# A change to a kernel

A Trainium2 kernel in raw Bass for eight cores. Each change is traced through the code before it is run; then its result is given, and at the end why.

## The inputs

From the reference program:

~~~python
D_MODEL = 1024
BATCH = 8
SEQ = 4096
DEPTH = 4
POOL_WIDTH = D_MODEL // 2
POOL_WINDOWS = (2, 4, 8, 16)
N_POOL_GROUPS = 4
POOL_GROUP = POOL_WIDTH // N_POOL_GROUPS
POOL_MAX_WINDOW = 16
CONV_WIDTH = D_MODEL // 2
CONV_KERNEL = 31
LRU_WIDTH = D_MODEL
LRU_HEADS = 4
LRU_BLOCK = LRU_WIDTH // LRU_HEADS
LRU_CONV = 4
LRU_C = 8.0
N_BRANCHES = 3
IN_WIDTH = 2 * POOL_WIDTH + 3 * CONV_WIDTH + 2 * LRU_WIDTH + N_BRANCHES * D_MODEL
EPS = 1e-6
kernel_name = "hybrid_pool_conv_rglru_gated_trunk"
def setup_inputs(seed: int = 0) -> dict:
    key = jax.random.key(seed)
    ks = jax.random.split(key, 24)
    f32 = jnp.float32
    def nrm(k, shape, fan_in):
        return jax.random.normal(k, shape, f32) * (fan_in ** -0.5)
    def small(k, shape, s=0.01):
        return jax.random.normal(k, shape, f32) * s
    a0 = jax.random.uniform(ks[17], (DEPTH, LRU_WIDTH), f32, 0.9, 0.999)
    sig = a0 ** (1.0 / LRU_C)
    lru_lambda = jnp.log(sig) - jnp.log1p(-sig)
    return {
        "x": jax.random.normal(ks[0], (BATCH, SEQ, D_MODEL), f32),
        "norm_pre": 1.0 + small(ks[1], (DEPTH, D_MODEL), 0.05),
        "w_in": nrm(ks[2], (DEPTH, D_MODEL, IN_WIDTH), D_MODEL),
        "pool_w": nrm(ks[3], (DEPTH, N_POOL_GROUPS, POOL_GROUP, POOL_GROUP), POOL_GROUP),
        "pool_scale": 1.0 + small(ks[4], (DEPTH, POOL_WIDTH), 0.05),
        "w_pool_out": nrm(ks[5], (DEPTH, POOL_WIDTH, D_MODEL), POOL_WIDTH),
        "conv_dw": nrm(ks[6], (DEPTH, CONV_KERNEL, CONV_WIDTH), CONV_KERNEL),
        "conv_b": small(ks[7], (DEPTH, CONV_WIDTH)),
        "conv_ln_g": 1.0 + small(ks[8], (DEPTH, CONV_WIDTH), 0.05),
        "conv_ln_b": small(ks[9], (DEPTH, CONV_WIDTH)),
        "w_conv_out": nrm(ks[10], (DEPTH, CONV_WIDTH, D_MODEL), CONV_WIDTH),
        "lru_conv_w": nrm(ks[11], (DEPTH, LRU_CONV, LRU_WIDTH), LRU_CONV),
        "lru_conv_b": small(ks[12], (DEPTH, LRU_WIDTH)),
        "lru_wa": nrm(ks[13], (DEPTH, LRU_HEADS, LRU_BLOCK, LRU_BLOCK), LRU_BLOCK),
        "lru_ba": small(ks[14], (DEPTH, LRU_WIDTH)),
        "lru_wx": nrm(ks[15], (DEPTH, LRU_HEADS, LRU_BLOCK, LRU_BLOCK), LRU_BLOCK),
        "lru_bx": small(ks[16], (DEPTH, LRU_WIDTH)),
        "lru_lambda": lru_lambda,
        "w_lru_out": nrm(ks[18], (DEPTH, LRU_WIDTH, D_MODEL), LRU_WIDTH),
        "w_out": nrm(ks[19], (DEPTH, D_MODEL, D_MODEL), D_MODEL),
        "norm_post": 1.0 + small(ks[20], (DEPTH, D_MODEL), 0.05),
    }
~~~

## The kernel

This version passes the check below. Parts that the changes do not touch are left out, as marked.

~~~python
import numpy as np
import concourse.bass as bass
import concourse.mybir as mybir
from concourse.bass_utils import run_bass_kernel_spmd
F32 = mybir.dt.float32
F32R = mybir.dt.float32r
BF16 = mybir.dt.bfloat16
AF = mybir.ActivationFunctionType
ALU = mybir.AluOpType
D = 1024
SEQ = 4096
DEPTH = 4
T = 512
NKT = 8
INW = 7680
EPS = 1e-6
NVL = 132
NCONST = 1952
NPH = 4
NG = 16
NSH = 9
HIST = 8
CH = 4096
RING = 5
NSQ = 5
NBF = 6
NCF = 2
NPK = 23
PK_USED = [CH] * 15 + [512, CH, CH, CH, CH, CH, CH, CH]
NSC = 27
SC_USED = PK_USED + [CH] * 4
SETS = {AF.Silu: (1,), AF.Tanh: (1, 2), AF.Exp: (3, 2), AF.Ln: (3,)}
class Op:
    __slots__ = ("eng", "fn", "deps", "order", "sig", "val", "dma_key", "uid", "cost", "lat", "table",
                 "succ", "left", "ready", "due")
    def __init__(self, eng, fn, dma_key=None, uid=0, cost=0.3, lat=0.0, table=()):
        self.eng = eng
        self.fn = fn
# ... lines 39 to 44 left out
        self.cost = cost
        self.lat = lat
        self.table = table
        self.succ = []
        self.left = 0
        self.ready = 0.0
        self.due = 1e18
class Prog:
    ENGS = ("pe", "act", "dve", "pool", "sp")
# ... lines 54 to 59 left out
    def _dep(self, op, prod, raw):
# ... lines 61 to 67 left out
        if prod not in op.deps:
            op.deps.append(prod)
    def add(self, eng, fn, reads=(), writes=(), dma_key=None, cost=0.3, lat=0.0, table=()):
        self.n += 1
        op = Op(eng, fn, dma_key, self.n, cost, lat, table)
        for k in reads:
            b = self.bufs.setdefault(k, {"w": [], "r": []})
            for w in b["w"]:
                self._dep(op, w, True)
        for k in writes:
            b = self.bufs.setdefault(k, {"w": [], "r": []})
            for w in b["w"]:
                self._dep(op, w, False)
            for r in b["r"]:
                self._dep(op, r, False)
        for k in reads:
            self.bufs[k]["r"].append(op)
        for k in writes:
            b = self.bufs[k]
            b["w"] = [op]
            b["r"] = []
        self.all.append(op)
        return op
    def arrange(self):
# ... lines 92 to 108 left out
        table = 0
        dma_free = 0.0
        for o in self.all:
            if o.left == 0:
                wait[o.eng].append(o)
        done = 0
        self.span = 0.0
        while done < len(self.all):
            best, at = None, 1e18
            for e in self.ENGS:
                if wait[e]:
                    x = max(free[e], min(o.ready for o in wait[e]))
                    if x < at:
                        best, at = e, x
            assert best is not None, "no order"
            ready = [o for o in wait[best] if o.ready <= at + 1e-9]
            if best == "act":
                o = min(ready, key=lambda o: (o.due + (6.0 if o.table and table not in o.table else 0.0), o.uid))
# ... lines 127 to 143 left out
            for s in o.succ:
                s.ready = max(s.ready, at + cost if s.eng == best == "pe" else end + (0.15 if s.eng != best else 0.07))
                s.left -= 1
                if s.left == 0:
                    wait[s.eng].append(s)
    def emit(self, nc, sems, final_waits):
        for e in self.ENGS:
# ... lines 151 to 158 left out
        engs = {"pe": "tensor", "act": "scalar", "dve": "vector", "pool": "gpsimd", "sp": "sync"}
        def run(ename):
            def body(eng):
                waited = {}
                for op in self.ops[ename]:
                    need = {}
                    for d in op.deps:
                        key = d.dma_key if d.dma_key is not None else d.eng
                        need[key] = max(need.get(key, 0), d.val)
                    for key, val in need.items():
                        if waited.get(key, 0) >= val:
                            continue
                        eng.wait_ge(sems[key], val)
                        waited[key] = val
                    ins = op.fn(eng)
                    if op.dma_key is not None:
                        ins.then_inc(sems[op.dma_key], 16)
                    elif op.sig:
                        ins.then_inc(sems[ename], 1)
                if ename == "sp":
                    for key in final_waits:
                        if key in self.dma_cnt:
                            eng.wait_ge(sems[key], self.dma_cnt[key])
            return body
        with nc.Block() as block:
# ... lines 184 to 186 left out
def build_nc(n_tiles=SEQ // T, depth=DEPTH, debug=False):
    ntok = n_tiles * T
    nc = bass.Bass("TRN2", target_bir_lowering=False, dynamic_dma_scratch_size=1024)
    xT = nc.dram_tensor("xT", [NKT, 128, ntok], F32, kind="ExternalInput").ap()
    wpk = nc.dram_tensor("wpk", [depth, NPK, 128, CH], F32, kind="ExternalInput").ap()
    vecs_d = nc.dram_tensor("vecs", [128, DEPTH * NVL], F32, kind="ExternalInput").ap()
    cst_d = nc.dram_tensor("cst", [128, NCONST], F32, kind="ExternalInput").ap()
    oT = nc.dram_tensor("oT", [NKT, 128, ntok], F32, kind="ExternalOutput").ap()
    wsc = nc.dram_tensor("wsc", [depth, NSC, 128, CH], BF16, kind="Internal").ap()
    xsc = nc.dram_tensor("xsc", [NKT, 128, ntok], F32, kind="Internal").ap()
    P = Prog()
    import contextlib
    es = contextlib.ExitStack()
    with es:
        def sb(name, shape, dt):
            return es.enter_context(nc.sbuf_tensor(name, shape, dt))
        X = sb("X", [128, 2, NKT, T], F32)
        H = sb("H", [128, 2, NKT, T], BF16)
        UP = sb("UP", [128, 4, T], BF16)
        UC = sb("UC", [128, 4, T], BF16)
        UL = sb("UL", [128, 8, T], BF16)
        MB = sb("MB", [128, 8, T], BF16)
        M = sb("M", [128, 8, T], F32)
        RSTD = sb("RSTD", [128, 2, T], F32)
        PTOKS = sb("PTOKS", [128, T], BF16)
        HST = sb("HST", [128, 8], F32)
        C = sb("C", [128, 4, NPH, 128], BF16)
        CP = sb("CP", [128, NG, HIST + 128], BF16)
        SIL = MB[:, 0:4, :].rearrange("p f (g n) -> p f g n", g=4)
        M8 = sb("M8", [128, NG, NPH, 32], BF16)
        TAP = sb("TAP", [128, NG * NSH * NPH], BF16)
        EB = sb("EB", [128, 32], BF16)
        BONES = sb("BONES", [128, 128], F32R)
        R = sb("R", [128, 8, T + 4], BF16)
        FP = sb("FP", [128, 12, T], F32)
        FS = sb("FS", [128, 2, T], F32)
        PT = sb("PT", [128, 4, T], BF16)
        BP = sb("BP", [128, NBF, T], BF16)
        RNG = sb("RNG", [128, RING, CH], BF16)
        VEC = sb("VEC", [128, DEPTH * NVL], F32)
        DV = sb("DV", [128, DEPTH * 40], F32)
        TMPV = sb("TMPV", [128, 4 * 32], F32)
        ONES = sb("ONES", [128, 128], F32R)
        EPSD = sb("EPSD", [128, 4], F32)
        SQ = sb("SQ", [128, NSQ, T], F32R)
        LNA = sb("LNA", [128, 4, T], F32R)
        CF = sb("CF", [128, NCF, T], F32)
        BAND = sb("BAND", [128, 12, 128], BF16)
        PS = es.enter_context(nc.psum_tensor("PS", [128, 8, T], F32))
        dma_keys = (["xi0", "xi1", "xo0", "xo1", "vec", "cst", "cst1", "cst3", "tap", "cn", "pw"] + [f"xf{i}" for i in range(NKT)] + [f"xl{i}" for i in range(NKT)] + [f"cp{i}" for i in range(4)] + [f"wb{i}" for i in range(RING)]
                    + [f"ring{i}" for i in range(RING)] + [f"rc{i}" for i in range(RING)] + [f"wc{i}" for i in range(4)])
        sems = {k: es.enter_context(nc.semaphore(k)) for k in ["pe", "act", "dve", "pool", "sp"] + dma_keys}
        rot = {"b": 0, "p": 0, "c": 0, "q": 0, "wc": 0}
        def turn(kind, n):
            i = rot[kind] % n
            rot[kind] += 1
            return i
        def btile():
            i = turn("b", NBF)
            return BP[:, i, :], f"BP{i}"
        def qtile():
            i = turn("q", NSQ)
            return SQ[:, i, :], f"SQ{i}"
        def pbank():
            i = turn("p", 7)
            return PS[:, i, :], f"PS{i}"
        def mm(out, lhsT, rhs, start, stop, reads, writes, n=512):
            return P.add("pe", lambda e: e.matmul(out, lhsT, rhs, start=start, stop=stop), reads, writes,
                         cost=0.0025 + n * 0.00042, lat=0.2)
        def act(out, in_, func, reads, writes, bias=None, scale=None, n=512):
            kw = {}
            if bias is not None:
                kw["bias"] = bias
            if scale is not None:
                kw["scale"] = scale
            return P.add("act", lambda e: e.activation(out, in_, func, **kw), reads, writes,
                         cost=0.06 + n * 0.00086, lat=0.2, table=SETS.get(func, ()))
        def vcost(eng, n):
            return 0.1 + n * 0.0011 if eng == "dve" else 0.2 + n * 0.0021
        def tt(eng, out, in0, in1, op, reads, writes, n=512):
            return P.add(eng, lambda e: e.tensor_tensor(out, in0, in1, op), reads, writes, cost=vcost(eng, n), lat=0.1)
        def ts(eng, out, in0, s1, op0, reads, writes, s2=None, op1=None, n=512):
            if op1 is None:
                return P.add(eng, lambda e: e.tensor_scalar(out, in0, s1, None, op0), reads, writes, cost=vcost(eng, n), lat=0.1)
            return P.add(eng, lambda e: e.tensor_scalar(out, in0, s1, s2, op0, op1), reads, writes, cost=vcost(eng, n), lat=0.1)
        def stt(out, in0, scalar, in1, op0, op1, reads, writes, n=512):
            return P.add("dve", lambda e: e.scalar_tensor_tensor(out, in0, scalar, in1, op0, op1), reads, writes,
                         cost=vcost("dve", n), lat=0.1)
        def cp(eng, out, in_, reads, writes, n=512):
            return P.add(eng, lambda e: e.tensor_copy(out, in_), reads, writes, cost=vcost(eng, n), lat=0.1)
        def dma(out, in_, key, reads, writes, eng="sp", mb=1.0):
            return P.add(eng, lambda e: e.dma_start(out=out, in_=in_), reads, writes, dma_key=key,
                         cost=1.0 if eng == "pool" else 0.1, lat=3.5 * mb)
        dma(VEC[:], vecs_d[:, :], "vec", [], ["VEC"], mb=0.4)
        dma(BAND[:].rearrange("p a b -> p (a b)"), cst_d[:, 256:1792], "cst1", [], ["BAND"], eng="pool", mb=0.5)
        dma(EB[:], cst_d[:, 1792:1824], "cst3", [], ["EB"], eng="pool", mb=0.1)
        P.add("dve", lambda e: e.memset(FS[:, 0, 0:128], 1.0), [], ["FS0"], cost=0.2)
        cp("dve", ONES[:], FS[:, 0, 0:128], ["FS0"], ["ONES"], n=128)
        P.add("dve", lambda e: e.memset(FS[:, 1, 0:128], 0.0), [], ["FS1"])
        for q in range(NPH):
            P.add("dve", lambda e, q=q: e.memset(FS[q * 32:(q + 1) * 32, 1, q * 32:(q + 1) * 32], 1.0), [], ["FS1"])
        cp("dve", BONES[:], FS[:, 1, 0:128], ["FS1"], ["BONES"], n=128)
        P.add("pool", lambda e: e.memset(EPSD[:, 0:1], float(D * EPS)), [], ["EPSD"])
# ... lines 290 to 292 left out
        EPSH = sb("EPSH", [128, 1], F32)
# ... lines 294 to 314 left out
        def taps(l):
            dma(TAP[:], wpk[l, 15, :, 512:512 + NG * NSH * NPH], "tap", [], ["TAP"], eng="pool", mb=0.3)
        def last_shift(l):
            tt("dve", M8[:].rearrange("p g q f -> p (g q) f"), EB[:].unsqueeze(1).broadcast_to([128, 64, 32]),
               TAP[:, 512:576].unsqueeze(2).broadcast_to([128, 64, 32]), ALU.mult, ["EB", "TAP"], ["M8"], n=2048)
        nslot = [0]
        def next_chunk(l, t, c):
# ... lines 322 to 343 left out
            return RNG[:, s, :], key
        def fold(l):
            wt, wtk = RNG[:, nslot[0] % RING, :], f"RNG{nslot[0] % RING}"
            dma(wt, wpk[l, 0], f"rc{nslot[0] % RING}", [], [wtk], eng="pool", mb=2)
            nslot[0] += 1
            s = nslot[0] % RING
            out, ok = RNG[:, s, :], f"RNG{s}"
            nslot[0] += 1
            pw, pwk = btile()
            dma(pw, wpk[l, 15, :, 0:512], "pw", [], [pwk], eng="pool", mb=0.3)
            for kt in range(NKT):
                ps, pk = pbank()
                for g in range(4):
                    mm(ps[:, g * 128:(g + 1) * 128], wt[:, g * 1024 + kt * 128:g * 1024 + (kt + 1) * 128], pw[:, g * 128:(g + 1) * 128],
                       True, True, [wtk, pwk], [pk], n=128)
                act(out[:, kt * 512:(kt + 1) * 512], ps, AF.Copy, [pk], [ok])
            dma(wsc[l, 0], out, f"wb{s}", [ok], [f"WSC{l}_0"])
            return out, ok
        def cast_weights(l, c, when):
            used = SC_USED[c]
            q = turn("wc", 4)
            dma(wsc[l, c, :, 0:used], wpk[l, c, :, 0:used], f"wc{q}", [when], [f"WSC{l}_{c}", f"WCQ{q}"], eng="pool",
                mb=3 * used / 4096.0)
        SUMB = (PS[:, 7, :], "PS7")
        class NormSum:
            def __init__(self):
                self.n = 0
                self.tiles = []
                self.ready = []
            def add(self, src, reads):
                a, k = qtile()
                act(a, src, AF.Square, reads, [k])
                self.tiles.append((a, k))
                self.n += 1
                if self.n % 2 == 0:
                    self.join(self.n // 2 - 1, 2)
                if self.n % 4 == 0:
                    self.ready.append(self.tiles.pop())
            def join(self, i, n):
                (a, ak), (b, bk) = self.tiles[-2:]
                tt("pool", b, a.bitcast(F32), b.bitcast(F32), ALU.add, [ak, bk], [bk])
                self.tiles.pop(-2)
                if self.n % 4 == 0:
                    (a, ak), (b, bk) = self.tiles[-2:]
                    tt("pool", b, a.bitcast(F32), b.bitcast(F32), ALU.add, [ak, bk], [bk])
                    self.tiles.pop(-2)
            def step(self, i):
                a, k = self.ready[i]
                mm(SUMB[0], ONES[:], a, i == 0, i == NKT // 4 - 1, ["ONES", k], [SUMB[1]])
        def colsum(tiles, ones, onek):
            ps, pk = pbank()
            for i, (a, k) in enumerate(tiles):
                mm(ps, ones[:], a, i == 0, i == len(tiles) - 1, [onek, k], [pk])
            return ps, pk
        def rsqrt_of(out, ok, ps, pk, eps):
            act(out, ps, AF.Ln, [pk, "EPSD"], [ok], bias=eps)
            act(out, out, AF.Exp, [ok], [ok], scale=-0.5)
        def proj(w, wk, ncol, src, srck, nk=NKT):
            ps, pk = pbank()
            for kt in range(nk):
                mm(ps, w[:, kt, ncol:ncol + 128], src[:, kt, :], kt == 0, kt == nk - 1, [srck(kt), wk], [pk])
            return ps, pk
        class Tile:
            def __init__(self, l, t):
# ... lines 408 to 413 left out
                self.Hs = H[:, self.par]
            def vcol(self, off, i=0):
                return VEC[:, self.vb + off + i:self.vb + off + i + 1]
            def dcol(self, off, i=0):
                return DV[:, self.db + off + i:self.db + off + i + 1]
            def xk(self, i):
                return f"X{self.par}_{i}"
            def hk(self, i):
                return f"H{self.par}_{i}"
            def chunk(self, c, nk=NKT):
                w, wk = next_chunk(self.l, self.t, c)
                return w[:, 0:nk * (SC_USED[c] // nk)].rearrange("p (k f) -> p k f", k=nk), wk
            def hproj(self, w, wk, ncol):
                return proj(w, wk, ncol, self.Hs, self.hk)
            def load(self):
                src = xT if self.l == 0 else xsc
                if self.l == self.t == 0:
                    for k in range(NKT):
                        dma(self.Xs[:, k, :], src[k, :, self.tok], f"xf{k}", [], [self.xk(k)], mb=0.25)
                    return
                dma(self.Xs, src[:, :, self.tok].rearrange("k p t -> p k t"), f"xi{self.par}",
                    [f"XD{self.t}"], [self.xk(k) for k in range(NKT)], mb=2)
            def front(self):
                ns = NormSum()
                for kt in range(NKT):
                    ns.add(self.Xs[:, kt, :], [self.xk(kt)])
                yield
                ns.step(0)
                yield
                ns.step(1)
                ps, pk = SUMB
                rs = RSTD[:, 0, :]
                rsqrt_of(rs, "RS0", ps, pk, EPSD[:, 0:1])
                for kt in range(NKT):
                    stt(self.Hs[:, kt, :], self.Xs[:, kt, :], self.dcol(0, kt), rs, ALU.mult, ALU.mult,
                        [self.xk(kt), f"DVh{self.l}", "RS0"], [self.hk(kt)])
            def glu(self):
                allcp = [f"CP{p}_{g}" for p in range(4) for g in range(4)]
                if self.t == 0:
                    P.add("pool", lambda e: e.memset(CP[:, :, 0:HIST], 0.0), [], allcp)
                else:
                    cp("pool", CP[:, :, 0:HIST], CP[:, :, 128:128 + HIST], allcp, allcp, n=NG * HIST)
                w2, k2 = self.chunk(2)
                w3, k3 = self.chunk(3)
                for ft in range(4):
                    psv, pkv = self.hproj(w2, k2, ft * 128)
                    psg, pkg = self.hproj(w3, k3, ft * 128)
                    f, fk = FS[:, ft % 2, :], f"FS{ft % 2}"
                    f3 = f.rearrange("p (q n) -> p q n", q=NPH)
                    act(f3, psg.rearrange("p (n q) -> p q n", q=NPH), AF.Tanh, [pkg], [fk], scale=0.5)
                    stt(C[:, ft], f3, 1.0, psv.rearrange("p (n q) -> p q n", q=NPH), ALU.add, ALU.mult, [pkv, fk], [f"C{ft}"])
                for g4 in range(4):
                    for p in range(NPH):
                        dma(CP[p * 32:(p + 1) * 32, g4:NG:4, HIST:HIST + 128], C[g4 * 32:(g4 + 1) * 32, :, p, :], f"cp{g4}",
                            [f"C{f}" for f in range(4)], [f"CP{p}_{g4}"], mb=0.03)
            def rval(self):
                if self.t == 0:
                    P.add("pool", lambda e: e.memset(R[:, :, 0:3], 0.0), [], [f"R{f}" for f in range(8)])
                    P.add("pool", lambda e: e.memset(HST[:], 0.0), [], [f"HST{f}" for f in range(8)])
                else:
                    cp("pool", R[:, :, 0:3], R[:, :, T:T + 3], [f"R{f}" for f in range(8)], [f"R{f}" for f in range(8)], n=24)
                for half in range(2):
                    w, wk = self.chunk(5 + half)
                    for f4 in range(4):
                        ft = half * 4 + f4
                        ps, pk = self.hproj(w, wk, f4 * 128)
                        act(R[:, ft, 3:3 + T], ps, AF.Copy, [pk], [f"R{ft}"])
                        yield
            def pval(self):
                w, wk = fold(0) if self.l == self.t == 0 else next_chunk(self.l, self.t, 0)
                w = w.rearrange("p (k f) -> p k f", k=NKT)
                if self.t > 0:
                    cp("pool", PTOKS[:], PT[:, 3, :], ["PT3"], ["PTOKS"])
                for t4 in range(4):
                    ps, pk = pbank()
                    for kt in range(NKT):
                        mm(ps, self.Hs[:, kt, t4 * 128:(t4 + 1) * 128], w[:, kt, :], kt == 0, kt == NKT - 1,
                           [self.hk(kt), wk], [pk])
                    act(PT[:, t4, :], ps, AF.Copy, [pk], [f"PT{t4}"])
            def gate(self, c, dst, name, base=0):
                w, wk = self.chunk(c)
                for f in range(4):
                    ps, pk = self.hproj(w, wk, f * 128)
                    act(dst[:, base + f, :], ps, AF.Silu, [pk], [f"{name}{base + f}"])
# ... lines 498 to 509 left out
            def conv(self, ft):
                w, wk0 = next_chunk(self.l, self.t, 23 + ft)
                ps, pk = pbank()
                for g4 in range(4):
                    g = ft * 4 + g4
                    for m in range(NSH):
                        wm, wk = (w[:, (g4 * 8 + m) * 128:(g4 * 8 + m + 1) * 128], wk0) if m < 8 else (
                            M8[:, g].rearrange("p q f -> p (q f)"), "M8")
                        mm(ps[:, g4 * 128:(g4 + 1) * 128], wm, CP[:, g, HIST - m:HIST - m + 128], m == 0, m == NSH - 1,
                           [f"CP{p}_{g4}" for p in range(4)] + [wk], [pk], n=128)
                cb = VEC[:, self.vb + 20 + ft * 4:self.vb + 24 + ft * 4].unsqueeze(2).broadcast_to([128, 4, 128])
                tt("dve", LNA[:, ft, :].rearrange("p (g n) -> p g n", g=4), ps.rearrange("p (g n) -> p g n", g=4), cb, ALU.add,
                   [pk, "VEC"], [f"LNA{ft}"])
            def lnorm(self):
                csq = []
                for ft in range(4):
                    a2, a2k = qtile()
                    act(a2, LNA[:, ft, :].bitcast(F32), AF.Square, [f"LNA{ft}"], [a2k])
                    csq.append((a2, a2k))
                psm, pkm = colsum([(LNA[:, ft, :], f"LNA{ft}") for ft in range(4)], BONES, "BONES")
                pss, pks = colsum(csq, BONES, "BONES")
                s1, s2 = FS[:, 0, 256:384], FS[:, 1, 256:384]
                for ps, pk, i, s in ((psm, pkm, 0, s1), (pss, pks, 1, s2)):
                    act(FS[:, i, 0:256], ps[:, 0:256], AF.Copy, [pk], [f"FS{i}"], n=256)
                    tt("dve", FS[:, i, 0:256], FS[:, i, 0:256], ps[:, 256:512], ALU.add, [pk, f"FS{i}"], [f"FS{i}"], n=256)
                    tt("dve", s, FS[:, i, 0:128], FS[:, i, 128:256], ALU.add, [f"FS{i}"], [f"FS{i}"], n=128)
                q = FS[:, 1, 384:512]
                tt("dve", q, s1, s1, ALU.mult, ["FS0"], ["FS1"], n=128)
                stt(s2, s2, 512.0, q, ALU.mult, ALU.subtract, ["FS1"], ["FS1"], n=128)
                act(s2, s2, AF.Ln, ["FS1", "EPSD"], ["FS1"], bias=EPSD[:, 1:2], scale=1.0 / (512.0 * 512.0), n=128)
                act(s2, s2, AF.Exp, ["FS1"], ["FS1"], scale=-0.5, n=128)
                for ft in range(4):
                    x = LNA[:, ft, :].bitcast(F32).rearrange("p (g n) -> p g n", g=4)
                    a, ak = M[:, 4 + ft, :].rearrange("p (g n) -> p g n", g=4), f"M{4 + ft}"
                    stt(a, s1.unsqueeze(1).broadcast_to([128, 4, 128]), -1.0 / 512.0, x, ALU.mult, ALU.add,
                        [f"LNA{ft}", "FS0"], [ak])
                    tt("dve", a, a, s2.unsqueeze(1).broadcast_to([128, 4, 128]), ALU.mult, [ak, "FS1"], [ak])
                    for g4 in range(4):
                        g = ft * 4 + g4
                        act(SIL[:, ft, g4, :], a[:, g4, :], AF.Silu, [ak, "VEC"] + ([f"MB{ft}"] if g4 else []),
                            [f"SIL{g}"] + ([] if g4 else [f"MB{ft}"]), bias=self.vcol(52, g), scale=self.vcol(36, g), n=128)
                for g4 in range(4):
                    for q in range(NPH):
                        dma(C[g4 * 32:(g4 + 1) * 32, :, q, :], SIL[q * 32:(q + 1) * 32, :, g4, :], "cn",
                            [f"SIL{f * 4 + g4}" for f in range(4)] + [f"MB{f}" for f in range(4)], [f"CN{q}_{g4}"], mb=0.03)
                for ft in range(4):
                    tt("pool", UC[:, ft, :].rearrange("p (n q) -> p n q", q=NPH), C[:, ft].rearrange("p q n -> p n q"),
                       UC[:, ft, :].rearrange("p (n q) -> p n q", q=NPH), ALU.mult,
                       [f"CN{q}_{g4}" for q in range(4) for g4 in range(4)] + [f"C{ft}", f"UC{ft}"], [f"UC{ft}"])
            def lfp(self, hd, k):
                i = (hd % 2) * 6 + k
                return FP[:, i, :], f"FP{i}"
            def lru_weights(self):
                wax, self.waxk = next_chunk(self.l, self.t, 16)
                self.wav = wax[:, 0:2048].rearrange("p (h k f) -> p h k f", h=4, k=2)
                self.wxv = wax[:, 2048:4096].rearrange("p (h k f) -> p h k f", h=4, k=2)
            def lru_conv(self, hd):
                xcb = []
                for f2 in range(2):
                    ft = hd * 2 + f2
                    a, ak = self.lfp(hd, f2)
                    for k in range(4):
                        wk = self.vcol(100 + ft * 4 + k)
                        if k == 0:
                            ts("dve", a, R[:, ft, 0:T], wk, ALU.mult, [f"R{ft}", "VEC"], [ak], s2=self.vcol(68, ft), op1=ALU.add)
                        else:
                            stt(a, R[:, ft, k:k + T], wk, a, ALU.mult, ALU.add, [f"R{ft}", "VEC", ak], [ak])
                    b, bk = btile()
                    act(b, a, AF.Copy, [ak], [bk])
                    xcb.append((b, bk))
                self.xcb[hd] = xcb
            def lru_gates(self, hd):
                xcb = self.xcb[hd]
                for f2 in range(2):
                    ft = hd * 2 + f2
                    psr, pkr = pbank()
                    for k2 in range(2):
                        mm(psr, self.wav[:, hd, k2, f2 * 128:(f2 + 1) * 128], xcb[k2][0], k2 == 0, k2 == 1,
                           [xcb[k2][1], self.waxk], [pkr])
                    psi, pki = pbank()
                    for k2 in range(2):
                        mm(psi, self.wxv[:, hd, k2, f2 * 128:(f2 + 1) * 128], xcb[k2][0], k2 == 0, k2 == 1,
                           [xcb[k2][1], self.waxk], [pki])
                    rg, rgk = self.lfp(hd, 2 + f2)
                    ig, igk = self.lfp(hd, 4 + f2)
                    act(rg, psr, AF.Tanh, [pkr, f"DVl{self.l}"], [rgk], bias=self.dcol(24, ft), scale=0.5)
                    act(ig, psi, AF.Tanh, [pki, f"DVl{self.l}"], [igk], bias=self.dcol(32, ft), scale=0.5)
            def lru_scan(self, hd):
                for f2 in range(2):
                    ft = hd * 2 + f2
                    xc, xck = self.lfp(hd, f2)
                    av, avk = self.lfp(hd, 2 + f2)
                    ig, igk = self.lfp(hd, 4 + f2)
                    act(av, av, AF.Exp, [avk, f"DVl{self.l}"], [avk], scale=self.dcol(16, ft), bias=self.dcol(16, ft))
                    stt(xc, ig, 1.0, xc, ALU.add, ALU.mult, [igk, xck], [xck])
                    stt(ig, av, float(1.0 - 2.0 ** -24), av, ALU.min, ALU.mult, [avk], [igk])
                    act(ig, ig, AF.Ln, [igk, "EPSD"], [igk], bias=EPSD[:, 2:3], scale=-1.0)
                    act(ig, ig, AF.Exp, [igk, "EPSH"], [igk], bias=EPSH[:], scale=0.5)
                    tt("dve", xc, xc, ig, ALU.mult, [xck, igk], [xck])
                    P.add("dve", lambda e, av=av, xc=xc, ig=ig, ini=HST[:, ft:ft + 1]: e.tensor_tensor_scan(
                        ig, av, xc, ini, ALU.mult, ALU.add), [avk, xck, f"HST{ft}"], [igk], cost=1.3, lat=0.1)
                    cp("pool", HST[:, ft:ft + 1], ig[:, T - 1:T], [igk], [f"HST{ft}"], n=1)
                    tt("pool", UL[:, ft, :], ig, UL[:, ft, :], ALU.mult, [igk, f"UL{ft}"], [f"UL{ft}"])
            def merge(self, bi):
                wy, wg, U, nk, uname = [(17, (9, 10), UP, 4, "UP"), (18, (11, 12), UC, 4, "UC"),
                                        ((19, 20), (13, 14), UL, 8, "UL")][bi]
                for half in range(2):
                    g, gk = self.chunk(wg[half])
                    if bi < 2 and half == 0:
                        y, yk = self.chunk(wy, nk)
                    if bi == 2:
                        y, yk = self.chunk(wy[half], nk)
                    for j4 in range(4):
                        j = half * 4 + j4
                        psg, pkg = self.hproj(g, gk, j4 * 128)
                        psy, pky = proj(y, yk, j4 * 128 if bi == 2 else j * 128, U, lambda kt: f"{uname}{kt}", nk)
                        ci = turn("c", NCF)
                        f, fk = CF[:, ci, :], f"CF{ci}"
                        act(f, psg, AF.Tanh, [pkg], [fk], scale=0.5)
                        if bi == 0:
                            stt(M[:, j, :], f, 1.0, psy, ALU.add, ALU.mult, [pky, fk], [f"M{j}"])
                        else:
                            stt(f, f, 1.0, psy, ALU.add, ALU.mult, [pky, fk], [fk])
                            if bi == 1:
                                tt("pool", M[:, j, :], M[:, j, :], f, ALU.add, [f"M{j}", fk], [f"M{j}"])
                            else:
                                tt("pool", MB[:, j, :], M[:, j, :], f, ALU.add, [f"M{j}", fk], [f"MB{j}"])
                        yield
            def wout(self):
                ns = NormSum()
                for half in range(2):
                    w, wk = self.chunk(21 + half)
                    for j4 in range(4):
                        j = half * 4 + j4
                        ps, pk = proj(w, wk, j4 * 128, MB, lambda kt: f"MB{kt}")
                        act(M[:, j, :], ps, AF.Copy, [pk], [f"M{j}"])
                        ns.add(ps, [pk])
                        if j == 7:
                            ns.step(0)
                yield
                yield
                yield
                ns.step(1)
                rs = RSTD[:, 1, :]
                rsqrt_of(rs, "RS1", SUMB[0], SUMB[1], EPSD[:, 3:4])
                for j in range(NKT):
                    stt(M[:, j, :], M[:, j, :], self.dcol(8, j), rs, ALU.mult, ALU.mult, [f"M{j}", f"DVp{self.l}", "RS1"], [f"M{j}"])
                    tt("dve" if j % 2 == 0 else "pool", self.Xs[:, j, :], self.Xs[:, j, :], M[:, j, :], ALU.add,
                       [self.xk(j), f"M{j}"], [self.xk(j)])
                dst = oT if self.l == depth - 1 else xsc
                if self is seq[-1]:
                    for j in range(NKT):
                        dma(dst[j, :, self.tok], self.Xs[:, j, :], f"xl{j}", [self.xk(j)], [f"XL{j}"], mb=0.25)
                    return
                dma(dst[:, :, self.tok].rearrange("k p t -> p k t"), self.Xs, f"xo{self.par}",
                    [self.xk(k) for k in range(NKT)], [f"XD{self.t}"], mb=2)
        def run(steps):
            for _ in steps:
                pass
        seq = [Tile(l, t) for l in range(depth) for t in range(n_tiles)]
# ... lines 670 to 673 left out
        for n, cur in enumerate(seq):
            nxt = seq[n + 1] if n + 1 < len(seq) else None
            casts = []
            if cur.l + 1 < depth:
                casts = [c for c in range(1, NPK) if c != 15 and (2 + c % (n_tiles - 2) if cur.l == 0 else c % n_tiles) == cur.t]
            def some_casts(n, when):
                for c in casts[:n]:
                    cast_weights(cur.l + 1, c, when)
                del casts[:n]
            some_casts(1, cur.hk(0))
            if cur.t == min(1, n_tiles - 1) and cur.l + 1 < depth:
                taps(cur.l + 1)
            if cur.t == 0:
                last_shift(cur.l)
            if n:
                cur.glu()
            if cur.t == min(6, n_tiles - 1) and cur.l + 1 < depth:
                fold(cur.l + 1)
            tail = seq[n - 1].wout() if n else iter(())
            next(tail, None)
            for _ in cur.rval():
                next(tail, None)
            run(tail)
            if not n:
                cur.glu()
            cur.lru_conv(0)
            cur.lru_conv(1)
            if n:
                cur.conv(0)
            cur.pval()
            if not n:
                cur.conv(0)
            some_casts(1, "R7")
            cur.conv(1)
            cur.gate(7, UL, "UL", 0)
            cur.lru_weights()
            cur.lru_gates(0)
            cur.lru_scan(0)
            cur.gate(1, UP, "UP")
            cur.lru_gates(1)
            cur.lru_scan(1)
            cur.lru_conv(2)
            cur.lru_conv(3)
            cur.conv(2)
            cur.band()
            cur.gate(4, UC, "UC")
            cur.conv(3)
            cur.gate(8, UL, "UL", 4)
            some_casts(9, "C3")
            cur.lnorm()
            cur.lru_weights()
            cur.lru_gates(2)
            cur.lru_scan(2)
            if nxt is not None:
                nxt.load()
            for j, _ in enumerate(cur.merge(0)):
                if j == 3:
                    cur.lru_gates(3)
                    cur.lru_scan(3)
            fr = nxt.front() if nxt is not None else iter(())
            next(fr, None)
            for j, _ in enumerate(cur.merge(1)):
                if j >= 6:
                    next(fr, None)
            for j, _ in enumerate(cur.merge(2)):
                if j == 3:
                    run(fr)
        run(seq[-1].wout())
        P.arrange()
        P.emit(nc, sems, dma_keys)
    return nc
def _band_consts():
    cst = np.zeros((128, NCONST), np.float32)
    cst[:, 0:128] = np.eye(128, dtype=np.float32)
    cst[:, 128:256] = 1.0
# ... lines 749 to 760 left out
    cst[:, 1792:1824] = 0.5 * np.tile(np.eye(32, dtype=np.float32), (4, 1))
    cst[:, 1824:1952] = np.kron(np.eye(4), np.ones((32, 32)))
    return cst
def _pack(inputs, depth):
# ... lines 765 to 768 left out
    def kmaj(w):
        K, N = w.shape
# ... lines 771 to 773 left out
    for l in range(depth):
# ... lines 775 to 792 left out
        for off, name in ((20, "conv_b"), (36, "conv_ln_g"), (52, "conv_ln_b")):
            vecs[:, vb + off:vb + off + NG] = np.tile(f(name)[l].reshape(NG, 32).T, (NPH, 1))
# ... lines 795 to 801 left out
        tap = np.zeros((NPH, 32, NG, NSH * NPH), np.float32)
        for p in range(NPH):
            tap[p, :, :, p:p + 31] = lag
        tap = tap.reshape(128, NG, NSH * NPH)
        wpk[l, 15, :, 512:1024] = tap[:, :, 0:32].reshape(128, 512)
        wpk[l, 15, :, 1024:1088] = tap[:, :, 32:36].reshape(128, 64)
    return wpk, vecs
def run(inputs, n_tiles=SEQ // T, depth=DEPTH, n_cores=8, trace=False, debug=False):
    x = np.asarray(inputs["x"], dtype=np.float32)
    ntok = n_tiles * T
    wpk, vecs = _pack(inputs, depth)
    cst = _band_consts()
    nc = build_nc(n_tiles, depth, debug)
    in_maps = []
    for b in range(n_cores):
        xT = np.ascontiguousarray(x[b, :ntok, :].T).reshape(NKT, 128, ntok)
        in_maps.append({"xT": xT, "wpk": wpk, "vecs": vecs, "cst": cst})
    res = run_bass_kernel_spmd(nc, in_maps, core_ids=list(range(n_cores)), trace=trace)
    out = np.stack([r["oT"].reshape(D, ntok).T for r in res.results], axis=0)
    return out, res
def kernel(**inputs):
    out, _ = run(inputs)
    return np.ascontiguousarray(out.astype(np.float32))
~~~

## The check

Each version is built for the chip and then run in the instruction-level simulator with its race detector on. The run must end, and the outputs must be finite and agree with the reference within bounds. A version can fail by a data race, a semaphore race, a deadlock, NaN or inf, wrong values, a read of memory that it has not written, or a refusal by the build. The simulator fills memory that was never written with NaN and refuses most reads of bytes that still belong to an earlier tile. The race detector takes semaphore waits and drains, with what follows from them, as order. Queue order serves between TensorE's matmuls and transposes, except in the row-tile case below; on another engine it does not order a compute instruction's write after an earlier compute instruction's read, whatever the distance. It also counts as data races, when nothing orders them, two engines on one PSUM bank and 32-partition quadrant, reads included; two matmuls from different row tiles of one tiling mode into one bank and quadrant; and two Pool instructions in which different Q7 cores both read or both write the same 16 partitions, the cores being counted from each operand's start partition. A wait on an engine's compute instruction covers its earlier compute instructions. Most reads of SBUF or PSUM bytes last written under another tensor's name are refused, padding included.

## Change 1, to the kernel above

~~~diff
--- before.py
+++ after.py
@@ -259,24 +259,27 @@
                 kw["bias"] = bias
             if scale is not None:
                 kw["scale"] = scale
+            ptrs = int(bias is not None and not isinstance(bias, float)) + int(scale is not None and not isinstance(scale, float))
             return P.add("act", lambda e: e.activation(out, in_, func, **kw), reads, writes,
-                         cost=0.06 + n * 0.00086, lat=0.2, table=SETS.get(func, ()))
-        def vcost(eng, n):
-            return 0.1 + n * 0.0011 if eng == "dve" else 0.2 + n * 0.0021
+                         cost=0.08 + n * 0.00086 + 0.1 * ptrs, lat=0.2, table=SETS.get(func, ()))
+        def vcost(eng, n, reads):
+            if eng == "pool":
+                return 0.2 + n * 0.0025
+            return 0.1 + n * (0.00115 if any(r.startswith("PS") for r in reads) else 0.0014)
         def tt(eng, out, in0, in1, op, reads, writes, n=512):
-            return P.add(eng, lambda e: e.tensor_tensor(out, in0, in1, op), reads, writes, cost=vcost(eng, n), lat=0.1)
+            return P.add(eng, lambda e: e.tensor_tensor(out, in0, in1, op), reads, writes, cost=vcost(eng, n, reads), lat=0.1)
         def ts(eng, out, in0, s1, op0, reads, writes, s2=None, op1=None, n=512):
             if op1 is None:
-                return P.add(eng, lambda e: e.tensor_scalar(out, in0, s1, None, op0), reads, writes, cost=vcost(eng, n), lat=0.1)
-            return P.add(eng, lambda e: e.tensor_scalar(out, in0, s1, s2, op0, op1), reads, writes, cost=vcost(eng, n), lat=0.1)
+                return P.add(eng, lambda e: e.tensor_scalar(out, in0, s1, None, op0), reads, writes, cost=vcost(eng, n, reads), lat=0.1)
+            return P.add(eng, lambda e: e.tensor_scalar(out, in0, s1, s2, op0, op1), reads, writes, cost=vcost(eng, n, reads), lat=0.1)
         def stt(out, in0, scalar, in1, op0, op1, reads, writes, n=512):
             return P.add("dve", lambda e: e.scalar_tensor_tensor(out, in0, scalar, in1, op0, op1), reads, writes,
-                         cost=vcost("dve", n), lat=0.1)
+                         cost=vcost("dve", n, reads), lat=0.1)
         def cp(eng, out, in_, reads, writes, n=512):
-            return P.add(eng, lambda e: e.tensor_copy(out, in_), reads, writes, cost=vcost(eng, n), lat=0.1)
+            return P.add(eng, lambda e: e.tensor_copy(out, in_), reads, writes, cost=vcost(eng, n, reads), lat=0.1)
         def dma(out, in_, key, reads, writes, eng="sp", mb=1.0):
             return P.add(eng, lambda e: e.dma_start(out=out, in_=in_), reads, writes, dma_key=key,
-                         cost=1.0 if eng == "pool" else 0.1, lat=3.5 * mb)
+                         cost=1.0 if eng == "pool" else 0.5 if mb > 0.05 else 0.71, lat=3.0 * mb)
         dma(VEC[:], vecs_d[:, :], "vec", [], ["VEC"], mb=0.4)
         dma(BAND[:].rearrange("p a b -> p (a b)"), cst_d[:, 256:1792], "cst1", [], ["BAND"], eng="pool", mb=0.5)
         dma(EB[:], cst_d[:, 1792:1824], "cst3", [], ["EB"], eng="pool", mb=0.1)
@@ -367,29 +370,15 @@
         SUMB = (PS[:, 7, :], "PS7")
         class NormSum:
             def __init__(self):
-                self.n = 0
                 self.tiles = []
-                self.ready = []
             def add(self, src, reads):
                 a, k = qtile()
                 act(a, src, AF.Square, reads, [k])
                 self.tiles.append((a, k))
-                self.n += 1
-                if self.n % 2 == 0:
-                    self.join(self.n // 2 - 1, 2)
-                if self.n % 4 == 0:
-                    self.ready.append(self.tiles.pop())
-            def join(self, i, n):
-                (a, ak), (b, bk) = self.tiles[-2:]
-                tt("pool", b, a.bitcast(F32), b.bitcast(F32), ALU.add, [ak, bk], [bk])
-                self.tiles.pop(-2)
-                if self.n % 4 == 0:
-                    (a, ak), (b, bk) = self.tiles[-2:]
-                    tt("pool", b, a.bitcast(F32), b.bitcast(F32), ALU.add, [ak, bk], [bk])
-                    self.tiles.pop(-2)
             def step(self, i):
-                a, k = self.ready[i]
-                mm(SUMB[0], ONES[:], a, i == 0, i == NKT // 4 - 1, ["ONES", k], [SUMB[1]])
+                for k in range(4 * i, 4 * i + 4):
+                    a, key = self.tiles[k]
+                    mm(SUMB[0], ONES[:], a, k == 0, k == NKT - 1, ["ONES", key], [SUMB[1]])
         def colsum(tiles, ones, onek):
             ps, pk = pbank()
             for i, (a, k) in enumerate(tiles):
@@ -435,12 +424,11 @@
                     [f"XD{self.t}"], [self.xk(k) for k in range(NKT)], mb=2)
             def front(self):
                 ns = NormSum()
-                for kt in range(NKT):
-                    ns.add(self.Xs[:, kt, :], [self.xk(kt)])
-                yield
-                ns.step(0)
-                yield
-                ns.step(1)
+                for h in range(2):
+                    for kt in range(4 * h, 4 * h + 4):
+                        ns.add(self.Xs[:, kt, :], [self.xk(kt)])
+                    yield
+                    ns.step(h)
                 ps, pk = SUMB
                 rs = RSTD[:, 0, :]
                 rsqrt_of(rs, "RS0", ps, pk, EPSD[:, 0:1])
@@ -466,19 +454,18 @@
                     for p in range(NPH):
                         dma(CP[p * 32:(p + 1) * 32, g4:NG:4, HIST:HIST + 128], C[g4 * 32:(g4 + 1) * 32, :, p, :], f"cp{g4}",
                             [f"C{f}" for f in range(4)], [f"CP{p}_{g4}"], mb=0.03)
-            def rval(self):
+            def rval_start(self):
                 if self.t == 0:
                     P.add("pool", lambda e: e.memset(R[:, :, 0:3], 0.0), [], [f"R{f}" for f in range(8)])
                     P.add("pool", lambda e: e.memset(HST[:], 0.0), [], [f"HST{f}" for f in range(8)])
                 else:
                     cp("pool", R[:, :, 0:3], R[:, :, T:T + 3], [f"R{f}" for f in range(8)], [f"R{f}" for f in range(8)], n=24)
-                for half in range(2):
-                    w, wk = self.chunk(5 + half)
-                    for f4 in range(4):
-                        ft = half * 4 + f4
-                        ps, pk = self.hproj(w, wk, f4 * 128)
-                        act(R[:, ft, 3:3 + T], ps, AF.Copy, [pk], [f"R{ft}"])
-                        yield
+            def rval(self, half):
+                w, wk = self.chunk(5 + half)
+                for f4 in range(4):
+                    ft = half * 4 + f4
+                    ps, pk = self.hproj(w, wk, f4 * 128)
+                    act(R[:, ft, 3:3 + T], ps, AF.Copy, [pk], [f"R{ft}"])
             def pval(self):
                 w, wk = fold(0) if self.l == self.t == 0 else next_chunk(self.l, self.t, 0)
                 w = w.rearrange("p (k f) -> p k f", k=NKT)
@@ -553,7 +540,7 @@
                         dma(C[g4 * 32:(g4 + 1) * 32, :, q, :], SIL[q * 32:(q + 1) * 32, :, g4, :], "cn",
                             [f"SIL{f * 4 + g4}" for f in range(4)] + [f"MB{f}" for f in range(4)], [f"CN{q}_{g4}"], mb=0.03)
                 for ft in range(4):
-                    tt("pool", UC[:, ft, :].rearrange("p (n q) -> p n q", q=NPH), C[:, ft].rearrange("p q n -> p n q"),
+                    tt("dve", UC[:, ft, :].rearrange("p (n q) -> p n q", q=NPH), C[:, ft].rearrange("p q n -> p n q"),
                        UC[:, ft, :].rearrange("p (n q) -> p n q", q=NPH), ALU.mult,
                        [f"CN{q}_{g4}" for q in range(4) for g4 in range(4)] + [f"C{ft}", f"UC{ft}"], [f"UC{ft}"])
             def lfp(self, hd, k):
@@ -571,7 +558,8 @@
                     for k in range(4):
                         wk = self.vcol(100 + ft * 4 + k)
                         if k == 0:
-                            ts("dve", a, R[:, ft, 0:T], wk, ALU.mult, [f"R{ft}", "VEC"], [ak], s2=self.vcol(68, ft), op1=ALU.add)
+                            stt(a, R[:, ft, 0:T], wk, self.vcol(68, ft).broadcast_to([128, T]), ALU.mult, ALU.add,
+                                [f"R{ft}", "VEC"], [ak])
                         else:
                             stt(a, R[:, ft, k:k + T], wk, a, ALU.mult, ALU.add, [f"R{ft}", "VEC", ak], [ak])
                     b, bk = btile()
@@ -607,7 +595,7 @@
                     act(ig, ig, AF.Exp, [igk, "EPSH"], [igk], bias=EPSH[:], scale=0.5)
                     tt("dve", xc, xc, ig, ALU.mult, [xck, igk], [xck])
                     P.add("dve", lambda e, av=av, xc=xc, ig=ig, ini=HST[:, ft:ft + 1]: e.tensor_tensor_scan(
-                        ig, av, xc, ini, ALU.mult, ALU.add), [avk, xck, f"HST{ft}"], [igk], cost=1.3, lat=0.1)
+                        ig, av, xc, ini, ALU.mult, ALU.add), [avk, xck, f"HST{ft}"], [igk], cost=1.5, lat=0.1)
                     cp("pool", HST[:, ft:ft + 1], ig[:, T - 1:T], [igk], [f"HST{ft}"], n=1)
                     tt("pool", UL[:, ft, :], ig, UL[:, ft, :], ALU.mult, [igk, f"UL{ft}"], [f"UL{ft}"])
             def merge(self, bi):
@@ -643,11 +631,9 @@
                         j = half * 4 + j4
                         ps, pk = proj(w, wk, j4 * 128, MB, lambda kt: f"MB{kt}")
                         act(M[:, j, :], ps, AF.Copy, [pk], [f"M{j}"])
+                        if j == 4:
+                            ns.step(0)
                         ns.add(ps, [pk])
-                        if j == 7:
-                            ns.step(0)
-                yield
-                yield
                 yield
                 ns.step(1)
                 rs = RSTD[:, 1, :]
@@ -685,58 +671,52 @@
                 taps(cur.l + 1)
             if cur.t == 0:
                 last_shift(cur.l)
-            if n:
-                cur.glu()
-            if cur.t == min(6, n_tiles - 1) and cur.l + 1 < depth:
-                fold(cur.l + 1)
-            tail = seq[n - 1].wout() if n else iter(())
-            next(tail, None)
-            for _ in cur.rval():
-                next(tail, None)
-            run(tail)
-            if not n:
-                cur.glu()
+            cur.rval_start()
+            cur.rval(0)
             cur.lru_conv(0)
             cur.lru_conv(1)
-            if n:
-                cur.conv(0)
-            cur.pval()
-            if not n:
-                cur.conv(0)
-            some_casts(1, "R7")
-            cur.conv(1)
-            cur.gate(7, UL, "UL", 0)
+            cur.glu()
+            cur.rval(1)
             cur.lru_weights()
             cur.lru_gates(0)
             cur.lru_scan(0)
+            cur.lru_conv(2)
+            tail = seq[n - 1].wout() if n else iter(())
+            next(tail, None)
+            cur.lru_gates(1)
+            run(tail)
+            cur.lru_scan(1)
+            cur.lru_conv(3)
+            cur.conv(0)
+            cur.pval()
+            some_casts(1, "R7")
+            cur.conv(1)
+            if cur.t == min(6, n_tiles - 1) and cur.l + 1 < depth:
+                fold(cur.l + 1)
+            cur.gate(7, UL, "UL", 0)
+            cur.conv(2)
             cur.gate(1, UP, "UP")
-            cur.lru_gates(1)
-            cur.lru_scan(1)
-            cur.lru_conv(2)
-            cur.lru_conv(3)
-            cur.conv(2)
+            cur.conv(3)
+            cur.gate(4, UC, "UC")
+            cur.lnorm()
             cur.band()
-            cur.gate(4, UC, "UC")
-            cur.conv(3)
             cur.gate(8, UL, "UL", 4)
-            some_casts(9, "C3")
-            cur.lnorm()
+            some_casts(9, "LNA3")
             cur.lru_weights()
             cur.lru_gates(2)
             cur.lru_scan(2)
+            cur.lru_gates(3)
+            cur.lru_scan(3)
             if nxt is not None:
                 nxt.load()
-            for j, _ in enumerate(cur.merge(0)):
-                if j == 3:
-                    cur.lru_gates(3)
-                    cur.lru_scan(3)
+            run(cur.merge(0))
             fr = nxt.front() if nxt is not None else iter(())
             next(fr, None)
             for j, _ in enumerate(cur.merge(1)):
-                if j >= 6:
+                if j == 6:
                     next(fr, None)
             for j, _ in enumerate(cur.merge(2)):
-                if j == 3:
+                if j == 1:
                     run(fr)
         run(seq[-1].wout())
         P.arrange()
~~~

### Trace

1. Hunks in the diff's order.
 - Cost hunk: `act`, `vcost`, `tt`, `ts`, `stt`, `cp`, `dma` get new `cost`/`lat` numbers, which steer `arrange`.
 - `NormSum`: no `join` on Pool; eight SQ tiles go to PSUM bank 7, four per `step`.
 - `front`: two halves of four tiles.
 - `rval`: split into `rval_start` and `rval(half)`, touching R and HST.
 - `lnorm`: the last product on UC moves from Pool to Vector.
 - `lru_conv`: the k == 0 `ts` becomes `stt` with a broadcast `self.vcol(68, ft)`.
 - `lru_scan`: cost only.
 - `wout`: `step(0)` at j == 4, one yield.
 - Main loop: `glu`, `wout`, `pval`, `fold`, gates, scans, `band` and casts are reordered.
 - Merge loops: new stepping of `fr`.

2. Cost hunk. Does every caller of `vcost` pass reads? `tt`, `ts`, `stt` and `cp` all pass `reads`. `r.startswith("PS")` only picks a number. `ptrs` counts non-float bias or scale. The body of `arrange` is partly left out, but its printed part releases an op only when `s.left` reaches 0, so costs choose among ready ops and dependences stay.

3. `NormSum` against NSQ = 5. In `front`, tiles 0..3 take four consecutive slots, say SQ0..SQ3. `step(0)` reads them at k = 0..3. The second half takes SQ4, SQ0, SQ1, SQ2. Are SQ0..SQ2 overwritten too early? `step(0)` is added before the second half's squares, so each Square carries a dependence on the matmul that read its slot, through `for r in b["r"]`. `step(1)` then reads SQ4, SQ0, SQ1, SQ2. Closed.

4. `wout`: j = 0..3 add four tiles. At j == 4 the line `ns.step(0)` stands before `ns.add(ps, [pk])`, so `self.tiles` has indices 0..3. j = 4..7 add four more, and `step(1)` reads 4..7. Between the yield and `step(1)` only `lru_gates(1)` runs, which takes no `qtile` and no bank 7, since `pbank` rotates over 0..6. Start is k == 0 and stop is k == 7, one group in bank 7. Can front and wout groups overlap? Front ends with `run(fr)` at j == 1 of merge(2) in the previous trip, before this wout. They do not overlap.

5. The squares are written directly by ScalarE into F32R SQ, as `lnorm` does for `csq`, and matched with F32R `ONES`. `wout` reads `ps` for the M copy and the Square, both on ScalarE with key `pk`, and the next matmul to that bank waits on both. Operands are consistent.

6. `front` generator: first `next` adds four tiles; j == 6 of merge(1) runs `step(0)`, adds four and yields; `run(fr)` finishes. `nxt.load()` stands before. On the last tile `fr` is an empty iterator. Closed.

7. `rval_start` writes halo columns 0..2 of R from T..T+2 before `rval(0)` and `rval(1)` overwrite columns 3 on. `lru_conv(0)` and `(1)` read R0..R3, filled by `rval(0)`; `lru_conv(2)` and `(3)` follow `rval(1)`. Each read has its writer ahead.

8. New `stt` operand: `self.vcol(68, ft).broadcast_to([128, T])` is a [128,1] fp32 column of VEC read with step 0, beside R in SBUF from partition 0. Both start in the same quadrant, so the Trainium skill's page on VectorE (two SBUF inputs starting in different quadrants) raises no hang condition. `UC` on Vector has two SBUF inputs at partition 0 and keeps its keys `CN`, `C`, `UC`.

9. Ring slots: `lru_weights` takes chunk 16 at slot s; wout takes 21 and 22 at s+1 and s+2; `lru_gates(1)` then reads slot s. Only two of five slots were advanced. `next_chunk` is partly left out, so any order list inside it cannot be tested.

10. BP slots with NBF = 6: `lru_conv(0)` takes 0,1, `(1)` 2,3, `(2)` 4,5, and `(3)` takes 0,1 after `lru_gates(0)`. At the first tile `fold(0)` takes 2. xcb[2] and xcb[3] hold 4,5,0,1 until the late gates. Whether `band` draws more cannot be told, as its body is left out. Open, but unseen.

11. Reordered main loop, gates against scans. The old order was `cur.gate(7, UL, "UL", 0)`, then `lru_scan(0)` and `lru_scan(1)`. The new order is `lru_scan(0)`, wout, `lru_scan(1)`, `conv(0)`, `pval`, `conv(1)`, and only then `cur.gate(7, UL, "UL", 0)`. What does the scan do with UL? `tt("pool", UL[:, ft, :], ig, UL[:, ft, :], ALU.mult, [igk, f"UL{ft}"], [f"UL{ft}"])`. It reads UL as the already gated Silu value.

12. First trip, n = 0: `lru_scan(0)` has ft = 0, 1 and reads UL[:,0,:] and UL[:,1,:]; `lru_scan(1)` reads UL2 and UL3. Who writes them before? The printed writers of UL are `gate(7)`, `gate(8)` and the scans. `gate(7)` is added later and `gate(8)` covers 4..7 and is later still. Could the scheduler hoist `gate(7)`? Its Silu writes key `UL0`, so it depends on the scan's product through both write and read lists, and goes after. The product therefore reads 512 bf16 values per partition that no printed line has written, on every schedule.

13. Could setup fill UL? Lines 294 to 314 and 670 to 673 are left out; nothing printed suggests an initial write, and the earlier order needed none.

14. Even if initialised, the result is lost: `act(dst[:, base + f, :], ps, AF.Silu, ...)` overwrites UL0..UL3 without reading them, so merge(2) would use only silu(gate) for heads 0 and 1, with the recurrence dropped. On trip n = 1 and in the middle, the scan multiplies by the last tile's gate values and is overwritten the same way. Heads 2 and 3 are right, since `gate(8)` stands before `lru_scan(2)`.

15. Remaining places. `some_casts(9, "LNA3")` reads a key written in `conv(3)`. `conv(0)` to `conv(3)` follow `glu`, and `lnorm` follows all four and `gate(4)`. SIL writes MB after wout has read it. `band` now follows `lnorm`; its body is left out.

16. Ranking: first met and certain from the printed lines is the first tile's Pool product reading UL0 before any write. The NaN fill would make that product NaN, though later overwritten; the wrong LRU branch comes afterwards. The forecast is a refused read of memory never written, with wrong values as the later consequence.

Verdict before the run: it reads memory that it has not written, or goes out of bounds (chance of passing: 2 in 100).

### Result

The version read memory that it had not written, or went out of bounds.

~~~text
RuntimeError: Attempt to read data for sbuf tensor UL (id: 10) accessed memory that's uninitialized
~~~

## Trying a fix

Steps 11 and 12 found it: the tensor UL (id: 10) is read uninitialized by the Pool product in `lru_scan(0)`, ahead of `gate(7)`. A repair must put that gate before both `lru_scan(0)` and `lru_scan(1)`; before `lru_weights` it leaves chunk 16's slot distance unchanged.

~~~diff
--- before.py
+++ after.py
@@ -678,4 +678,5 @@
             cur.glu()
             cur.rval(1)
+            cur.gate(7, UL, "UL", 0)
             cur.lru_weights()
             cur.lru_gates(0)
@@ -694,5 +695,4 @@
             if cur.t == min(6, n_tiles - 1) and cur.l + 1 < depth:
                 fold(cur.l + 1)
-            cur.gate(7, UL, "UL", 0)
             cur.conv(2)
             cur.gate(1, UP, "UP")
~~~

The Silu of gate 7 becomes the recorded writer of UL0 to UL3, so each product waits for it and nothing overwrites the product before `merge(2)`. UP, UC and UL4 to UL7 already have their gates first. Chunk 16 still sees only chunks 21 and 22 before `lru_gates(1)`. The remaining risk is a hidden fault: `band` and `next_chunk` are left out, and `fold` takes a BP slot while four hold `xcb` tiles. A pass is likely. Chance of passing: 83 in 100.

The patched version passed the check.

The pass confirms that the early gate cures the fault: every UL product now has its Silu ahead. It gives up only the late place of `gate(7)`; the rest of the change stands, and the patched version was not run on a chip. "must put that gate before both" is too strong: preceding the four products suffices. The message names no instruction, so `lru_scan(0)` is likely, and the slot distance rests on the left-out `next_chunk`.

## Why change 1 failed

The deciding rule comes from the code and the message: a value must be written before the read-modify-write that consumes it, and `add` builds dependences only on ops added earlier. Before the change, `gate(7)` stood ahead of `lru_scan(0)` and protected these lines. A chip would compute wrong values too, by the code alone (not run): on the first tile the product takes leftover bytes, and on every tile the later Silu overwrites the product, so `merge(2)` loses the recurrence of heads 0 and 1.

The trace in hindsight. Steps 11 and 12 decided it: the order of `gate(7)` against the scans, then the search for an earlier writer of UL.

Step 12 has one false detail: the Silu depends on the product "through both write and read lists". The product both reads and writes `UL0`, and after listing an op's reads `add` sets `b["w"] = [op]` and `b["r"] = []` for each key it writes, so only the write list carries the dependence; the conclusion stands.

Step 13 left setup lines open; the message settles that they did not fill the bytes read. Steps 9 and 10 rested on `next_chunk` and `band`, left out. The patched version keeps the order of the BP draws and passed, so the check found no fault there. The overwrite in step 14, a second effect of the same misplacement, is absent from the patched version; it was never seen by itself in a run.

To carry over. When calls in a hand-ordered program are moved, list each buffer that a moved step reads, writes or updates in place, and check that each producer is still added before its consumer on every tile. On the first tile a missing producer of an SBUF buffer that nothing has written yet shows in most cases as a read of unwritten memory; on a later tile it can be a stale value. Dependence tracking keeps whatever order the calls are made in, including a wrong one.
